# A change to a kernel

A Trainium2 kernel in raw Bass. Each change is traced through the code before it is run; then its result is given, and at the end why.

## The inputs

From the reference program:

~~~python
D_MODEL = 1024
BATCH = 1
SEQ = 512
DEPTH = 1
CHUNK = 64
RWKV_HEADS = 16
RWKV_HEAD_DIM = 64
RWKV_DIM = RWKV_HEADS * RWKV_HEAD_DIM
DECAY_LORA = 64
ICL_LORA = 64
GATE_LORA = 128
RWKV_COLS = 3 * RWKV_DIM + DECAY_LORA + ICL_LORA + GATE_LORA
RWKV_SPLITS = (RWKV_DIM, 2 * RWKV_DIM, 3 * RWKV_DIM, 3 * RWKV_DIM + DECAY_LORA, 3 * RWKV_DIM + DECAY_LORA + ICL_LORA)
GN_EPS = 64e-5
ATT_HQ = 16
ATT_HKV = 4
ATT_GROUP = ATT_HQ // ATT_HKV
ATT_DH = 64
WINDOW = 128
WINDOW_CHUNKS = WINDOW // CHUNK
Q_COLS = ATT_HQ * ATT_DH
KV_COLS = ATT_HKV * ATT_DH
QKV_COLS = Q_COLS + 2 * KV_COLS
N_BRANCH = 2
GATE_COLS = N_BRANCH * D_MODEL
IN_COLS = RWKV_COLS + QKV_COLS + GATE_COLS
D_FF = 2816
CONV_WIDTH = 3
RMS_EPS = 1e-6
NEG_INF = -1e30
kernel_name = 'hybrid_rwkv7_swa_sink_convffn'
_drawn_inputs = setup_inputs
def setup_inputs(seed: int = 0) -> dict:
    key = jax.random.key(seed)
    ks = jax.random.split(key, 32)
    f32 = jnp.float32
    L = DEPTH
    def nrm(k, shape, scale):
        return jax.random.normal(k, shape, f32) * scale
    return {
        'x': nrm(ks[0], (BATCH, SEQ, D_MODEL), 1.0),
        'norm1_g': 1.0 + nrm(ks[1], (L, D_MODEL), 0.05),
        'w_in': nrm(ks[2], (L, D_MODEL, IN_COLS), D_MODEL ** -0.5),
        'rwkv_mu': jax.random.uniform(ks[3], (L, RWKV_COLS), f32),
        'w0': jax.random.uniform(ks[4], (L, RWKV_DIM), f32, -6.0, 0.0),
        'w2': nrm(ks[5], (L, DECAY_LORA, RWKV_DIM), 0.1),
        'a0': nrm(ks[6], (L, RWKV_DIM), 0.5),
        'a2': nrm(ks[7], (L, ICL_LORA, RWKV_DIM), ICL_LORA ** -0.5),
        'g2': nrm(ks[8], (L, GATE_LORA, RWKV_DIM), GATE_LORA ** -0.5),
        'k_k': 0.85 + nrm(ks[9], (L, RWKV_DIM), 0.05),
        'k_a': 1.0 + nrm(ks[10], (L, RWKV_DIM), 0.05),
        'r_k': nrm(ks[11], (L, RWKV_HEADS, RWKV_HEAD_DIM), 0.1),
        'lnx_w': 1.0 + nrm(ks[12], (L, RWKV_DIM), 0.05),
        'lnx_b': nrm(ks[13], (L, RWKV_DIM), 0.02),
        'b_qkv': nrm(ks[14], (L, QKV_COLS), 0.02),
        'attn_sink': nrm(ks[15], (L, ATT_HQ), 1.0),
        'gate_b': nrm(ks[16], (L, GATE_COLS), 0.1),
        'w_proj_a': nrm(ks[17], (L, RWKV_DIM, D_MODEL), RWKV_DIM ** -0.5),
        'w_proj_b': nrm(ks[18], (L, Q_COLS, D_MODEL), Q_COLS ** -0.5),
        'w_out': nrm(ks[19], (L, D_MODEL, D_MODEL), D_MODEL ** -0.5),
        'norm2_g': 1.0 + nrm(ks[20], (L, D_MODEL), 0.05),
        'w_up': nrm(ks[21], (L, D_MODEL, 2 * D_FF), D_MODEL ** -0.5),
        'conv_w': nrm(ks[22], (L, CONV_WIDTH, 2 * D_FF), CONV_WIDTH ** -0.5),
        'conv_b': nrm(ks[23], (L, 2 * D_FF), 0.02),
        'w_down': nrm(ks[24], (L, D_FF, D_MODEL), D_FF ** -0.5),
        'normf_g': 1.0 + nrm(ks[25], (D_MODEL,), 0.05),
    }
def setup_inputs(seed=0):
    import zlib
    import numpy as np
    out = dict(_drawn_inputs(seed))
    spreads = {}
    factors = {'w2': 4.484,
     'k_k': 4.216,
     'k_a': 3.26,
     'lnx_w': 3.757,
     'lnx_b': 8.0,
     'b_qkv': 4.393,
     'attn_sink': 8.0,
     'gate_b': 4.425,
     'conv_b': 4.033}
    for name, (base, spread) in spreads.items():
        noise = np.random.default_rng([zlib.crc32(name.encode()), seed]).standard_normal(out[name].shape)
        drawn = base * np.exp(spread * noise) if base else spread * noise
        out[name] = __import__('jax').numpy.asarray(drawn.astype(out[name].dtype))
    for name, factor in factors.items():
        out[name] = (out[name] * factor).astype(out[name].dtype)
    return out
~~~

## The kernel

This version passes the check below. Parts that the changes do not touch are left out, as marked.

~~~python
from contextlib import ExitStack, contextmanager
import numpy as np
import concourse.bass as bass
from concourse import mybir
F32 = mybir.dt.float32
F32R = mybir.dt.float32r
F16 = mybir.dt.float16
U32 = mybir.dt.uint32
ALU = mybir.AluOpType
ACT = mybir.ActivationFunctionType
AX = mybir.AxisListType.X
P = 128
T = 512
D = 1024
KT = D // P
NT = T // P
C = 128
HD = 64
PAIRS = 8
DFF = 2816
FT = DFF // P
# ... lines 22 to 26 left out
RKV_TILES = 17
FILL_BANK = (7, 4, 7)
SCORE_BANK = (0, 1, 2, 3, 4, 5, 0, 1)
# ... lines 30 to 35 stand in the diff
FILL_V = N_GATE - N_FILL
N_DOWN = N_UP + 2 * FT
N_END = N_DOWN + FT
RESIDENT = FT - 4
LAST_COLS = (slice(0, 512), slice(512, 768), slice(768, 1024))
SEAM = 640
PARAMS, N_PAR = {}, 0
for _name, _n in (("g1", 8), ("gn2", 8), ("mu", 26), ("w0", 8), ("a0", 8), ("kk", 8), ("ka", 8),
                  ("rk", 8), ("lw", 8), ("lb", 8), ("bq", 12), ("bg", 16),
# ... lines 45 to 52 left out
        self.eng, self.sem, self.base, self.k = eng, sem, 0, 0
# ... lines 54 to 65 left out
def build(nc, x, norm1_g, w_in, rwkv_mu, w0, w2, a0, a2, g2, k_k, k_a, r_k, lnx_w, lnx_b,
          b_qkv, attn_sink, gate_b, w_proj_a, w_proj_b, w_out, norm2_g, w_up, conv_w,
          conv_b, w_down, normf_g, out):
    with ExitStack() as ctx:
        def sb(name, shape, dt=F32):
            return ctx.enter_context(nc.sbuf_tensor(name, shape, dt))
        def sem(name):
            return ctx.enter_context(nc.semaphore(name))
        ident = sb("ident", [P, P])
        ident16 = sb("ident16", [P, P], F16)
        headones = sb("headones", [P, P])
        headmean = sb("headmean", [P, P])
        meancols = sb("meancols", [P, P // NT])
        keycols = sb("keycols", [P, 2 * P // NT])
        krow = sb("krow", [P, P])
# ... lines 81 to 107 left out
        K = 1024
# ... lines 109 to 115 left out
            def take(name, shape, dt=F32):
                t = at(place[0], name, shape, dt)
                place[0] += size(shape, dt)
                assert place[0] <= end, name
                return t
            return take
        XHL, ZR, QR, KVR = 0, 32 * K, 80 * K, 96 * K
        WR = KVR + 2 * 2 * (T + AC) * 4
        xh = at(XHL, "xh", [P, KT, T], F32R)
        xl = at(XHL + 16 * K, "xl", [P, KT, T], F32R)
# ... lines 126 to 132 left out
        rows = at(QR + 4 * K, "rows", [P, 3, P])
        take = taker(WR, arena_bytes)
# ... lines 135 to 146 left out
        take = taker(PREP, arena_bytes)
# ... lines 148 to 152 left out
        bp = take("bp", [P, T])
        kp = take("kp", [P, T])
        shared = PREP + 20 * K + 32
# ... lines 156 to 162 stand in the diff
        take = taker(shared, shared + 10 * K)
        ysq = take("ysq", [P, T])
        q67 = at(shared + 2 * K, "q67", [P, 2, T])
        n1, v1, n2, yy = (take(name, [P, NT, 2, C], F16) for name in ("n1", "v1", "n2", "yy"))
        take = taker(QR, KVR)
# ... lines 168 to 172 left out
        zp = take("zp", [P, P])
# ... lines 174 to 185 stand in the diff
        ybl = at(ZR + 32 * K, "ybl", [P, KT, T], F32R)
# ... lines 187 to 206 left out
        whx = at(XHL + 16 * K, "whx", [P, 2, KT, P], F32R)
# ... lines 208 to 213 stand in the diff
        w_lo = sem("w_lo")
# ... lines 215 to 254 left out
        lora_ps = sem("lora_ps")
# ... lines 256 to 265 stand in the diff
        ops_ready = sem("ops_ready")
        kmod_ready = sem("kmod_ready")
        rk_product = sem("rk_product")
        rk_ready = sem("rk_ready")
# ... lines 270 to 297 left out
        var_ps = sem("var_ps")
        std_ready = sem("std_ready")
        std_ps = sem("std_ps")
        vex_ready = sem("vex_ready")
        rstd_ps = sem("rstd_ps")
        bonus_ps = sem("bonus_ps")
# ... lines 304 to 358 left out
        def _(sp):
            def load(n, b, pieces, reuse=True):
                if reuse:
                    sp.wait_ge(w_lo, n - 3)
                for dst, src in pieces:
                    sp.dma_start(dst, src).then_inc(loaded[b], 16)
# ... lines 365 to 377 left out
            for h in range(2):
                dst = rows[:, 0, h * HD:(h + 1) * HD]
                sp.dma_start(dst[o:o + 8], bqv[h]).then_inc(rows_in, 16)
                sp.dma_start(dst[o + 8:o + 10], bkv[0][h]).then_inc(rows_in, 16)
                sp.dma_start(dst[o + 10:o + 12], bkv[1][h]).then_inc(rows_in, 16)
# ... lines 383 to 415 left out
            with sp.Fori(0, FT // 2) as i:
                for u in range(4):
                    b = (2 + u) % RAW
                    src = w_up_v[:, :, (u % 2) * DFF:][:, :, bass.ts(i * 2 + u // 2, P)]
# ... lines 420 to 432 left out
        def _(pool):
# ... lines 434 to 447 left out
            for i in range(3):
                src = conv_w[0][i].rearrange("(n p) -> n p", p=P)
                dst = rows[(i % 2) * 44:(i % 2) * 44 + 44, 1 + i // 2, :]
                pool.dma_start(dst, src).then_inc(rows_in_pool, 16)
# ... lines 452 to 458 left out
            for b in range(2):
                for u in range(4):
                    g, ii = divmod(u, 2)
                    src = sv[b][g][ii:ii + 1].to_broadcast([HD, 2])
# ... lines 463 to 504 left out
            pool.dma_start(lora[0:HD, :], w2[0]).then_inc(misc_in, 16)
            pool.dma_start(lora[HD:P, :], a2[0]).then_inc(misc_in, 16)
            pool.dma_start(g2s[:, :], g2[0]).then_inc(misc_in, 16)
            def attention_out(c):
                pool.wait_ge(o_done, c + 1)
                cols = slice(c * AC, (c + 1) * AC)
                pool.dma_start(attn[:, :, cols], q[:, :, cols]).then_inc(q_stored, 16)
# ... lines 512 to 518 left out
            def bonus_product(n):
                pool.wait_ge(kmod_ready, n + 1)
                pool.wait_ge(ops_ready, n + 1)
                pool.tensor_tensor(z[:, n + 8, :], z[:, n, :], kmod[:, :], ALU.mult)\
                    .then_inc(rk_product, 1)
            def attention_back(i):
# ... lines 525 to 528 left out
                dst = qb[:, 2 * i:2 * i + 2, :] if i < 3 else q67[:, :, :]
                pool.dma_start(dst, attn[:, 2 * i:2 * i + 2, :]).then_inc(q_back[i], 16)
            for c in range(6):
                attention_out(c)
            pool.wait_ge(scores_ps, 16)
            pool.wait_ge(vwin_in, 8)
            chain(pool.memset(gb[:, :, :, :], 0.0))
            own = gb[:, :, :, 0:C].rearrange("p j h t -> p (j h) t")
# ... lines 537 to 549 stand in the diff
                    for i in range(3):
                        attention_back(i)
# ... lines 552 to 558 stand in the diff
            attention_back(3)
            for u in range(2):
# ... lines 561 to 582 left out
        def _(act):
            chain = Chain(act, act_chain)
            def split(n, b, hb, first=False):
# ... lines 586 to 588 left out
                act.activation(flat(whi[:, hb]), flat(raw[:, b]), ACT.Copy).then_inc(w_hi, 1)
            def split_down(u):
                n = N_DOWN + u
                dst = whx if u in (RESIDENT, RESIDENT + 1) else whi
# ... lines 593 to 605 left out
            for j in range(NT):
                if j == 2:
                    act.wait_ge(par_t, 1)
                    act.activation(par[:, 0:KT], ps[7][:, 0:KT], ACT.Copy).then_inc(g1_ready, 1)
# ... lines 610 to 612 left out
                if j:
                    lo = 0 if j == 1 else j
                    act.activation(stat[:, 4 + lo:5 + j], stat[:, lo:j + 1], ACT.Sqrt,
                                   scale=1.0 / D, bias=eps_col[:, 0:1]).then_inc(x_sq, 1)
            split(0, 0, 0, first=True)
            act.wait_ge(g1_ready, 1)
            for k in range(KT):
                act.wait_ge(x_t, k + 1)
                act.activation(xh[:, k, :], ps[k][:, :], ACT.Copy,
                               scale=col["g1"][:, k:k + 1]).then_inc(xh_ready, 1)
            split(1, 1, 1, first=True)
            act.wait_ge(par_t, 2)
            act.activation(par[:, KT:N_PAR], ps[7][:, KT:N_PAR], ACT.Copy).then_inc(par_ready, 1)
# ... lines 626 to 639 left out
            def biased(dst, n, bank, func, bias):
                act.wait_ge(slot_done, n + 1)
                act.activation(dst, ps[bank][:, :], func, bias=bias).then_inc(ps_free, 1)
# ... lines 643 to 650 left out
            def window(c):
                act.activation(qc[:, :, :], q[:, :, bass.ds(c * AC, AC)], ACT.Copy,
                               scale=HD ** -0.5).then_inc(win_in, 1)
# ... lines 654 to 656 left out
            def values_back(c):
                act.wait_ge(vtok_ps, c + 1)
                act.activation(vtok[:, :, :, :],
                               ps[4][:, 0:2 * P].rearrange("p (g h v) -> p g h v", g=2, h=2),
                               ACT.Copy).then_inc(vtok_ready, 1)
# ... lines 662 to 667 left out
            def pcol(name, n):
                o = PARAMS[name][0] + n
                return par[:, o:o + 1]
            def key_square(n):
                act.activation(ksq[:, n, :], z[:, n + 8, :], ACT.Square, scale=pcol("kk", n))\
                    .then_inc(sq_ready, 1)
# ... lines 674 to 682 stand in the diff
                               bias=whalf[:, n:n + 1]).then_inc(tanh_ready, 1)
            def rate_tanh(n, bank=5):
                act.wait_ge(lora_ps, n * 2 + 2)
                act.activation(t1[:, :], ps[bank][:, :], ACT.Tanh, scale=0.5,
                               bias=ahalf[:, n:n + 1]).then_inc(tanh_ready, 1)
            def exponentials_of(n):
# ... lines 689 to 691 left out
                act.activation(e[:, :, 0:1], cum[:, :, C // 2 - 1:C // 2], ACT.Exp, scale=-1.0)
                act.activation(em[:, :].unsqueeze(2), cum[:, :, C // 2 - 1:C // 2], ACT.Exp)
                act.activation(ei[:, :], t0[:, :], ACT.Exp, scale=-1.0).then_inc(exps_ready, 1)
                table(ACT.Sqrt)
            def norm_square(d):
                act.wait_ge(out_ps, 2 * d + 2)
                act.activation(ysq[:, :], ps[6][:, :], ACT.Square).then_inc(ysq_ready, 1)
                act.activation(ysb[:, :], ps[6][:, :], ACT.Copy, scale=pcol("lw", d))\
# ... lines 700 to 705 stand in the diff
            def fill_out(t):
                n, bank = N_FILL + t, FILL_BANK[t % 3]
                if t < FILL_V:
                    keep(z[:, RKV_TILES + t, :], n, bank, RKV_TILES + t)
# ... lines 710 to 714 left out
            def weights(n):
                split(n, n % RAW, n % HL)
            def token_copies(n):
# ... lines 718 to 720 left out
                act.activation(flat(btok), ps[3][:, :], ACT.Copy).then_inc(tok_ready, 1)
                act.wait_ge(tok_ps, n * 3 + 3)
                act.activation(flat(ktok), ps[1][:, :], ACT.Copy).then_inc(tok_ready, 1)
            def score_copy(n):
                act.wait_ge(g_ready, n * 8 + 4)
                act.activation(n1[:, :, :, :], gb[:, :, :, 0:C], ACT.Copy).then_inc(n1_ready, 1)
            def hi_part(dst, src, i):
                act.activation(flat(dst[:, 2 * i:2 * i + 2]), flat(src[:, 2 * i:2 * i + 2]),
                               ACT.Copy).then_inc(yh_ready, 1)
            def group(t, g):
                return t[:, 2 * g:2 * g + 2].rearrange("p j h t -> p (j h t)")
            def invert(n, d, following):
                def transposed(lv):
                    for g in range(2):
                        act.wait_ge(x_ps, n * (2 * LEVELS - 2) + (2 * lv + g - 1))
                        dst = high_half(group(xx, g), lv)
                        src = high_half(ps[2 * g + 1][:, :], lv)
                        act.activation(dst, src, ACT.Copy).then_inc(x_ready, 1)
                for lv in range(LEVELS):
                    if lv:
# ... lines 741 to 755 stand in the diff
                            decay_tanh(n + 1)
                transposed(LEVELS - 1)
                for g in range(2):
                    act.wait_ge(r_ps, n * 2 + g + 1)
                    act.activation(v1[:, 2 * g:2 * g + 2].rearrange("p j h t -> p (j h t)"),
                                   ps[2 * g][:, :], ACT.Copy).then_inc(r_ready, 1)
                if following:
                    rate_tanh(n + 1)
                    exponentials_of(n + 1)
            def rkv(t):
                n = N_RKV + t
                if t < RKV_TILES - 1:
                    weights(n + 2)
# ... lines 769 to 784 left out
            for t in range(RKV_TILES):
# ... lines 786 to 807 left out
                if t == RKV_TILES - 2:
                    act.wait_ge(consts, 3)
                    key_norm()
                    table(ACT.Tanh)
# ... lines 812 to 818 stand in the diff
            token_copies(0)
            invert(0, None, True)
            for n in range(1, PAIRS):
                following = n < PAIRS - 1
                weights(N_FILL + 3 * n)
                if not following:
# ... lines 825 to 831 left out
                weights(N_FILL + 3 * n + 1)
                token_copies(n)
                invert(n, n - 1, following)
            weights(N_PROJ + 1)
# ... lines 836 to 842 stand in the diff
            norm_square(PAIRS - 1)
# ... lines 844 to 846 left out
            weights(N_PROJ + 2)
            act.wait_ge(pair_done, PAIRS)
            act.activation(yah[:, 7, :], z[:, 7, :], ACT.Copy).then_inc(yh_ready, 1)
            def projections(i, first=False):
                for u in range(4):
# ... lines 852 to 858 left out
                    if u % 2:
                        act.wait_ge(mix_ready, m + 1)
                        act.activation(mh[:, bass.ds(m, 1), :], ta[:, u // 2, :].unsqueeze(1),
                                       ACT.Copy).then_inc(mh_ready, 1)
            def x1_turned(m):
                act.wait_ge(x1_t, m + 1)
                act.activation(x1[:, m, :], ps[4 + m % 2][:, :], ACT.Copy).then_inc(x1t_ready, 1)
# ... lines 866 to 868 left out
            for i in range(2):
                for u in range(4):
# ... lines 871 to 881 left out
                    act.activation(xnh[:, m, :], x1[:, m, :], ACT.Copy,
                                   scale=col["gn2"][:, m:m + 1]).then_inc(xnh_ready, 1)
# ... lines 884 to 889 left out
            act.activation(rs1[:, :], ps[3][:, :], ACT.Copy).then_inc(rs_ready, 1)
            for m in (KT - 2, KT - 1):
                x1_turned(m)
            with act.Fori(0, FT // 2) as i:
                for u in range(4):
# ... lines 895 to 898 left out
                    act.activation(c[:, :], sq1[:, u % 2, :], ACT.Identity,
                                   scale=par[:, bass.ds(j + (PARAMS["cw2"][0] + half), 1)],
# ... lines 901 to 930 left out
            act.activation(flat(ot)[:, SEAM:D], flat(ot)[:, SEAM:D], ACT.Copy,
                           scale=stat[:, 7 + NT:8 + NT]).then_inc(out_ready[1], 1)
        @block.vector
        def _(dve):
# ... lines 935 to 939 left out
            def lo_part(dst, src, hi, s, k):
                dve.tensor_tensor(dst, src, hi.bitcast(F32), ALU.subtract).then_inc(s, k)
            for i, (lo, hi) in enumerate(((0, 2), (2, 3), (3, 4))):
                dve.wait_ge(x_sq, i + 1)
                dve.reciprocal(stat[:, 8 + lo:8 + hi], stat[:, 4 + lo:4 + hi]).then_inc(x_inv, 1)
# ... lines 945 to 974 left out
            def maxima(c):
                mask = notfirst[:, bass.ds(c * AC, P)].unsqueeze(1).to_broadcast([P, 4, P])
                dve.wait_ge(scores_ps, 2 * c + 2)
                for half in range(2):
                    last = dve.tensor_tensor(sc[:, half:8:2, :],
# ... lines 980 to 994 left out
            def pcol(name, n):
                o = PARAMS[name][0] + n
                return par[:, o:o + 1]
            def tile(n):
                return z[:, n, :]
            def chunks(t):
                return t.rearrange("p (j t) -> p j t", t=C)
            def decays(n):
# ... lines 1003 to 1006 left out
                dve.tensor_tensor(chunks(t0[:, :]), chunks(wcum[:, :]),
                                  chunks(wcum[:, :])[:, :, C // 2 - 1:C // 2].to_broadcast(
                                      [P, NT, C]), ALU.subtract).then_inc(rel_ready, 1)
            def prepare(n):
# ... lines 1011 to 1017 stand in the diff
                    dve.wait_ge(tanh_ready, n * 2 + 2)
                    chain(dve.tensor_scalar(t1[:, :], t1[:, :], 0.5, 0.5, ALU.mult, ALU.add))
                def factor():
                    chain(dve.tensor_scalar(t2[:, :], t1[:, :], 1.0, pcol("ka", n), ALU.subtract,
# ... lines 1022 to 1042 left out
            def value_tokens(n):
# ... lines 1044 to 1046 left out
                chain(dve.tensor_reduce(vsum[:, :], ps[2][:, :].rearrange("p (u v) -> p u v", v=HD), AX,
                                        ALU.add))
                dve.scalar_tensor_tensor(vp[:, :, :].rearrange("p j (h v) -> p (j h) v", v=HD),
                                         vsum[:, :].unsqueeze(2).to_broadcast([P, 2 * NT, HD]),
                                         -1.0 / HD,
                                         ps[2][:, :].rearrange("p (u v) -> p u v", v=HD), ALU.mult,
                                         ALU.add).then_inc(vp_ready, 1)
            def spread(dst, src):
                return dve.tensor_copy(dst[:, :].rearrange("p (u v) -> p u v", v=HD),
                                       src[:, :].unsqueeze(2).to_broadcast([P, 2 * NT, HD]))
# ... lines 1057 to 1070 stand in the diff
                spread(ysq, ystd).then_inc(vex_ready, 1)
            def masked(n, f):
                j0, h = (f % 4) // 2 * 2, f % 2
                dst = (gb, gk)[f // 4][:, j0:j0 + 2, h, :]
# ... lines 1075 to 1078 left out
                dve.copy_predicated(dst, causal[:, :].bitcast(U32).unsqueeze(1)
                                    .to_broadcast([P, 2, 2 * C]),
# ... lines 1081 to 1089 stand in the diff
                chain(dve.tensor_tensor(ysb[:, :], ysb[:, :], ps[6][:, :], ALU.mult))
            def with_bonus(d):
                product = tile(d + 8) if d < PAIRS - 1 else bp[:, :]
                chain(dve.scalar_tensor_tensor(ysb[:, :], ysb[:, :], pcol("lb", d), product,
                                               ALU.add, ALU.add))
# ... lines 1095 to 1098 left out
            def weights(n):
                split(n, n % RAW, n % HL)
            def weights_half(n, half):
                ks = slice(half * KT // 2, (half + 1) * KT // 2)
                if half == 0:
                    dve.wait_ge(w_hi, n + 1)
                last = dve.tensor_tensor(flat(wlo[:, n % HL, ks]), flat(raw[:, n % RAW, ks]),
                                         flat(whi[:, n % HL, ks]).bitcast(F32), ALU.subtract)
                if half:
                    last.then_inc(w_lo, 1)
# ... lines 1109 to 1111 left out
            def invert(n, d, following):
                dve.wait_ge(rk_product, n + 1)
# ... lines 1114 to 1118 left out
                for lv in range(LEVELS):
                    for g in range(2):
# ... lines 1121 to 1129 left out
                        mask = low_half(level_mask[:, lv, :], lv).unsqueeze(1)\
                            .to_broadcast([P, 4, n_b, m])
# ... lines 1132 to 1141 left out
                                .then_inc(y_ready[g], 1)
# ... lines 1143 to 1158 stand in the diff
                if following:
# ... lines 1160 to 1187 left out
            def y_lo(t, i, order):
                dst, src, hi = ((yal, z, yah), (ybl, qb, ybh))[t]
# ... lines 1190 to 1203 left out
            for t in range(RKV_TILES):
# ... lines 1205 to 1215 left out
                        .then_inc(o_done, 1)
# ... lines 1217 to 1223 stand in the diff
            n = N_RKV + RKV_TILES - 1
            for piece in prep[:6]:
                piece()
            shift(z[:, RKV_TILES - 1, :], n, (RKV_TILES - 1) % 2, RKV_TILES - 1)
            for piece in prep[6:]:
                piece()
            weights(n + 2)
# ... lines 1231 to 1234 left out
            for n in range(1, PAIRS):
# ... lines 1236 to 1239 left out
                weights(N_FILL + 3 * n)
                fill_low(3 * n - 1)
                for f in range(6):
                    masked(n, f)
# ... lines 1244 to 1250 stand in the diff
                dve.wait_ge(yh_ready, order + 1)
                lo_part(dst, src, hi, yl_ready, 1)
            scan(PAIRS - 1, {("first",): [lambda: weights(N_PROJ + 1)],
                             (0, "u"): [lambda: add_bonus(PAIRS - 1)],
# ... lines 1255 to 1318 left out
            with chain.loop(FT // 2, 4) as i:
                for u in range(4):
                    n, j = i * 4 + N_UP + u, i * 2 + u // 2
                    c, src, half = (cg, cv)[u % 2], sq1[:, u % 2, :], (u % 2) * FT
# ... lines 1323 to 1357 left out
            def inverse(j):
                dve.wait_ge(y_rms, j + 1)
                dve.reciprocal(stat[:, 8 + j:9 + j], stat[:, 4 + j:5 + j]).then_inc(y_inv, 1)
# ... lines 1361 to 1394 left out
        def _(pe):
# ... lines 1396 to 1433 left out
            def product(n, hb, bank, hi, lo, kn=KT, first=True, last=True, tile_n=None, ready=None):
                pe.wait_ge(w_lo, n + 1)
                if first and tile_n is not None:
                    pe.wait_ge(ps_free, tile_n - 1)
                for k in range(kn):
                    if ready:
                        ready(k)
                    pe.matmul(ps[bank][:, :], whi[:, hb, k, :], hi(k), start=first and k == 0,
                              stop=False)
                    pe.matmul(ps[bank][:, :], whi[:, hb, k, :], lo(k), start=False, stop=False)
                    ins = pe.matmul(ps[bank][:, :], wlo[:, hb, k, :], hi(k), start=False,
                                    stop=last and k == kn - 1)
                ins.then_inc(slot_done, 1)
            pe.wait_ge(consts, 1)
            pe.wait_ge(g1_in, 16)
            pe.transpose(ps[7][:, 0:KT], rows[0:KT, 0, :], ident[0:KT, 0:KT]).then_inc(par_t, 1)
# ... lines 1450 to 1459 left out
            def xs(t):
                return lambda k: t[:, k, :]
            product(0, 0, 0, xs(xh), xs(xl), ready=lambda k: pe.wait_ge(xl_ready, k + 1))
# ... lines 1463 to 1484 left out
            def values(c):
                pe.wait_ge(vwin_in, c + 1)
                for g in range(2):
                    ins = pe.transpose(ps[4][:, g * P:(g + 1) * P], vc[:, g, :], ident[:, :])
# ... lines 1489 to 1491 left out
            for u in range(4):
                if u == 3:
                    attention_scores(0)
                product(N_QKV + 8 + u, u % 2, u % 2, xs(xh), xs(xl), tile_n=N_QKV + 8 + u)
            L2 = 2 * LEVELS - 2
            def small_products(n, banks=(6, 5)):
                cols = slice(n * P, (n + 1) * P)
                for h in range(2):
# ... lines 1500 to 1510 stand in the diff
                    ins = pe.transpose(ps[bank][:, j * P:(j + 1) * P], src[:, j * P:(j + 1) * P],
                                       ident[:, :])
                return ins
            def key_sums():
                pe.wait_ge(sq_ready, PAIRS)
                for n in range(PAIRS):
                    o = 2 * PAIRS * 2 - 2 - 2 * n
                    for j in range(NT):
                        r = j * (P // NT)
                        ins = pe.matmul(ps[2][r:r + P // NT, 0:C], keycols[:, o:o + P // NT],
# ... lines 1521 to 1532 stand in the diff
            def bonus(d, bank=5):
                pe.wait_ge(rk_product, d + 1)
                pe.wait_ge(rk_ready, d + 1)
                pe.matmul(ps[bank][:, :], rkones[:, :], z[:, d + 8, :], start=True, stop=True)\
                    .then_inc(bonus_ps, 1)
            def gate(d, bank=5):
                pe.matmul(ps[bank][:, :], g2s[:, d * P:(d + 1) * P], lora_g_in[:, :], start=True,
                          stop=True).then_inc(gmul_ps, 1)
# ... lines 1541 to 1547 stand in the diff
            def scores(n, d, fill):
                pe.wait_ge(ops_ready, n + 1)
                if n == 0:
                    pe.wait_ge(ps_free, N_FILL)
                for f in range(0, 8, 2):
                    src, j0 = (bp, kp)[f // 4], f % 4
                    if f == 6:
                        pe.wait_ge(g_ready, n * 8 + 2)
                    for j in range(j0, j0 + 2):
                        for h in range(2):
                            hs = slice(h * HD, (h + 1) * HD)
                            ins = pe.matmul(ps[SCORE_BANK[f + h]][:, (j - j0) * 2 * C:
                                                                  (j - j0 + 1) * 2 * C],
                                            src[hs, j * C:(j + 1) * C], ar[hs, 1 - n % 2, j, :],
# ... lines 1562 to 1564 left out
                if d is not None:
                    norm_var(d)
                fill("scores")
                if d is not None:
                    turned_var(d)
                pe.wait_ge(g_ready, n * 8 + 3)
                turned(2, z[:, n + 16, :]).then_inc(tok_ps, 1)
                pe.wait_ge(g_ready, n * 8 + 4)
                turned(3, bp).then_inc(tok_ps, 1)
                if d is not None:
                    deviations(d)
# ... lines 1576 to 1583 stand in the diff
                        pe.wait_ge(y_start, n * 2 + g + 1)
                    else:
# ... lines 1586 to 1592 left out
                    return ins
                pe.wait_ge(n1_ready, n + 1)
# ... lines 1595 to 1602 stand in the diff
                        if lv == 0:
                            if g == 1:
# ... lines 1605 to 1635 left out
                                            start=True, stop=True)
                        ins.then_inc(y_ps, 1)
# ... lines 1638 to 1644 stand in the diff
                for g in range(2):
# ... lines 1646 to 1653 left out
                pe.wait_ge(ps_free, N_FILL + 3 * n + 2)
                for h in range(2):
                    hs = slice(h * HD, (h + 1) * HD)
# ... lines 1657 to 1668 left out
            def scan(d, fill):
# ... lines 1670 to 1684 left out
                for j in range(NT):
# ... lines 1686 to 1696 left out
                    if j < NT - 1:
                        if j:
                            pe.matmul(sb_, ident[:, :], stm[:, j % 2, :], start=True, stop=False)
# ... lines 1700 to 1711 left out
                    else:
# ... lines 1713 to 1720 stand in the diff
            FILL_FIRST = {"scores": 1, "centred": 1, "tokens": 1, (0, "masks"): 1, (1, "masks"): 1,
                          (1, "update"): 1, (2, "update"): 1, (3, "masks"): 1, (4, "masks"): 1,
                          (4, "update"): 1, (5, "masks"): 1, (5, "update"): 1, (6, "masks"): 1,
                          (6, "update"): 1, "remainder": 1, "inverse": 2}
            SCAN_FIRST = {(1, "state"): 1}
            FILL_LAST = {"tokens": 1, (0, "masks"): 2, (1, "masks"): 1, (1, "update"): 1,
                         (2, "masks"): 1, (2, "update"): 1, (3, "masks"): 1, (4, "masks"): 2,
                         (4, "update"): 1, (5, "masks"): 1, (5, "update"): 1, (6, "masks"): 1,
                         (6, "update"): 1, "remainder": 1, "inverse": 2}
            class Filler:
                def __init__(self):
                    self.t = -1
                    self.following()
                def following(self):
# ... lines 1735 to 1754 left out
            for t in range(RKV_TILES):
# ... lines 1756 to 1767 left out
                if t - 1 in CHUNK_TILE:
# ... lines 1769 to 1772 left out
                    for u in range(8):
# ... lines 1774 to 1777 left out
                        hs = slice(half * HD, (half + 1) * HD)
# ... lines 1779 to 1784 left out
                if t == RKV_TILES - 2:
                    pe.wait_ge(consts, 3)
                    pe.wait_ge(misc_in, 16 * 11)
# ... lines 1788 to 1805 stand in the diff
                invert(n, n - 1, n < PAIRS - 1, by(FILL if n < PAIRS - 1 else FILL_LAST))
            assert filler.t == 23 and tb.m == 12
            pe.wait_ge(xf_ready, 2 * PAIRS)
            bonus(PAIRS - 1, 2)
# ... lines 1810 to 1918 left out
def kernel(**inputs):
# ... lines 1920 to 1923 left out
    for name in _INS:
        a = np.ascontiguousarray(inputs[name])
        arrays[f"in_{name}"] = a
        args.append(nc.dram_tensor(f"in_{name}", a.shape, mybir.dt.from_np(a.dtype),
                                   kind="ExternalInput").ap())
# ... lines 1929 to 1931 left out
~~~

## The check

Each version is built for the chip and then run in the instruction-level simulator with its race detector on. The run must end, and the outputs must be finite and agree with the reference within bounds. A version can fail by a data race, a semaphore race, a deadlock, NaN or inf, wrong values, a read of memory that it has not written, or a refusal by the build. The simulator fills memory that was never written with NaN and refuses most reads of bytes that still belong to an earlier tile.

## Change 1, to the kernel above

~~~diff
--- before.py
+++ after.py
@@ -30,6 +30,7 @@
 WARM = 24
 HALF_EXP = float(-0.5 * np.exp(-0.5))
 NEG = -1e30
+KEY0 = 2 * PAIRS * 2 - 2
 RAW, HL = 4, 2
 N_AUX, N_QKV, N_RKV, N_GATE, N_PROJ, N_OUT, N_UP = 0, 2, 14, 38, 54, 70, 78
 N_FILL = N_RKV + RKV_TILES
@@ -156,7 +157,6 @@
         assert shared >= PREP + 4 * (3 * T + NT * (C + 1) + 4 * NT * C + 2 * T)
         take = taker(shared, arena_bytes)
         kqn, kkn, kmod, t1, ei = (take(name, [P, T]) for name in ("kqn", "kkn", "kmod", "t1", "ei"))
-        knorm = take("knorm", [P, NT, 2 * PAIRS])
         ystd = take("ystd", [P, 2 * NT])
         em = take("em", [P, NT])
         carry = take("carry", [P, 2, NT])
@@ -174,12 +174,14 @@
         yrow = take("yrow", [P, P])
         stm = take("stm", [P, 2, P])
         rkones = take("rkones", [P, P])
+        brow = take("brow", [P, P])
         take = taker(KVR, PREP)
         gb = take("gb", [P, NT, 2, 2 * C])
         gst = take("gst", [P, 2, T])
         xx = take("xx", [P, NT, 2, C], F16)
         ysb = take("ysb", [P, T])
         gk = take("gk", [P, NT, 2, 2 * C])
+        rkcols = take("rkcols", [P, P // NT])
         yah = at(XHL, "yah", [P, KT, T], F32R)
         yal = at(XHL + 16 * K, "yal", [P, KT, T], F32R)
         ybh = at(ZR + 16 * K, "ybh", [P, KT, T], F32R)
@@ -208,6 +210,8 @@
         wlx = at(XHL + 24 * K, "wlx", [P, 2, KT, P], F32R)
         gates = nc.dram_tensor("gates_scratch", (16, P, T), F32, kind="Internal").ap()
         attn = nc.dram_tensor("attn_scratch", (P, KT, T), F32, kind="Internal").ap()
+        key_rows = nc.dram_tensor("key_scratch", (P, P), F32, kind="Internal").ap()
+        bonus_rows = nc.dram_tensor("bonus_scratch", (P, P), F32, kind="Internal").ap()
         ps = [ctx.enter_context(nc.psum_tensor(f"ps{b}", [P, T], F32)) for b in range(8)]
         loaded = [sem(f"loaded{b}") for b in range(RAW)]
         w_hi = sem("w_hi")
@@ -256,10 +260,11 @@
         sq_ready = sem("sq_ready")
         ss_ps = sem("ss_ps")
         norm_ready = sem("norm_ready")
-        norm_ps = sem("norm_ps")
-        kex_ready = sem("kex_ready")
-        kn_ps = sem("kn_ps")
-        kqn_ready = sem("kqn_ready")
+        krow_ready = sem("krow_ready")
+        krow_stored = sem("krow_stored")
+        kqn_in = sem("kqn_in")
+        brow_stored = sem("brow_stored")
+        bonus_in = sem("bonus_in")
         tanh_ready = sem("tanh_ready")
         rel_ready = sem("rel_ready")
         exps_ready = sem("exps_ready")
@@ -537,13 +542,32 @@
             pool.affine_select(out=own, in_=own, compare_op=ALU.not_equal, fill=-1.0, base=0,
                                pattern=[[0, 2 * NT], [-1, C]], channel_multiplier=1)\
                 .then_inc(cleared, 1)
-            for c in (6, 7):
-                attention_out(c)
+            def by_head(rows, c):
+                return rows.rearrange("(j c) t -> c j t", j=NT)[c:c + 1].to_broadcast([HD, NT, P])
+            def key_norms_in(n):
+                for h in range(2):
+                    pool.dma_start(kqn[h * HD:(h + 1) * HD, :].rearrange("p (j t) -> p j t", j=NT),
+                                   by_head(key_rows, 2 * n + h)).then_inc(kqn_in, 16)
+            def bonus_back(d):
+                pool.wait_ge(std_ready, d + 1)
+                pool.dma_start(bonus_rows, brow[:, :]).then_inc(brow_stored, 16)
+                pool.wait_ge(brow_stored, 16 * (d + 1))
+                for h in range(2):
+                    pool.dma_start(z[h * HD:(h + 1) * HD, d + 8, :]
+                                   .rearrange("p (j t) -> p j t", j=NT),
+                                   by_head(bonus_rows, h)).then_inc(bonus_in, 16)
+            attention_out(6)
+            pool.wait_ge(krow_ready, 1)
+            pool.dma_start(key_rows, krow[:, :]).then_inc(krow_stored, 16)
+            pool.wait_ge(krow_stored, 16)
+            key_norms_in(0)
+            attention_out(7)
             pool.wait_ge(ops_ready, 1)
             pool.memset(gk[:, :, :, :], 0.0).then_inc(cleared, 1)
             bonus_product(0)
             pool.wait_ge(q_stored, 16 * 8)
             pool.memset(zp[:, :], 0.0).then_inc(cleared, 1)
+            key_norms_in(1)
             remainder(0)
             for n in range(1, PAIRS):
                 if n == PAIRS - 1:
@@ -552,7 +576,11 @@
                 bonus_product(n)
                 if 3 * n - 1 >= FILL_V:
                     gate_out(3 * n - 1 - FILL_V)
+                bonus_back(n - 1)
                 remainder(n)
+                if n < PAIRS - 1:
+                    pool.wait_ge(rstd_ps, n)
+                    key_norms_in(n + 1)
                 for t in (3 * n, 3 * n + 1):
                     if t >= FILL_V:
                         gate_out(t - FILL_V)
@@ -674,9 +702,6 @@
             def key_norm():
                 act.wait_ge(ss_ps, 1)
                 act.activation(krow[:, :], ps[2][:, 0:P], ACT.Sqrt).then_inc(norm_ready, 1)
-            def key_norm_back(n, bank=6):
-                act.wait_ge(kn_ps, n + 1)
-                act.activation(kqn[:, :], ps[bank][:, :], ACT.Copy).then_inc(kqn_ready, 1)
             def decay_tanh(n, bank=6):
                 act.wait_ge(lora_ps, n * 2 + 1)
                 act.activation(t0[:, :], ps[bank][:, :], ACT.Tanh, scale=0.5,
@@ -700,6 +725,8 @@
                     .then_inc(y_scaled, 1)
             def deviation(d):
                 act.wait_ge(var_ps, d + 1)
+                if d < PAIRS - 1:
+                    act.activation(brow[:, :], ps[6][:, P:2 * P], ACT.Copy)
                 act.activation(yrow[:, :], ps[6][:, 0:P], ACT.Sqrt, bias=eps_col[:, 1:2])\
                     .then_inc(std_ready, 1)
             og = PARAMS["bg"][0]
@@ -741,15 +768,15 @@
                         if lv > 1:
                             transposed(lv - 1)
                     if lv == 2:
-                        act.activation(rkones[:, :], headones[:, :], ACT.Copy, scale=pcol("rk", n))\
+                        dst, src = (rkcols, keycols[:, KEY0:KEY0 + P // NT]) if following else \
+                            (rkones, headones[:, :])
+                        act.activation(dst[:, :], src, ACT.Copy, scale=pcol("rk", n))\
                             .then_inc(rk_ready, 1)
                     if lv == 2 and following:
                         table(ACT.Tanh)
                     if lv == 3:
                         fill_out(3 * n)
                         weights(N_FILL + 3 * n + 2)
-                    if lv == 5 and following:
-                        key_norm_back(n + 1)
                     if lv == 6:
                         fill_out(3 * n + 1)
                         if following:
@@ -812,7 +839,6 @@
                     decay_tanh(0, 3)
                     rate_tanh(0, 4)
                 if t == RKV_TILES - 1:
-                    key_norm_back(0, 2)
                     exponentials_of(0)
                 rkv(t)
             score_copy(0)
@@ -836,7 +862,7 @@
             for i in range(3):
                 hi_part(yah, z, i)
             act.wait_ge(q_back[3], 16)
-            act.wait_ge(bonus_ps, PAIRS)
+            act.wait_ge(bonus_ps, 1)
             act.wait_ge(pair_done, PAIRS - 1)
             act.activation(flat(ybh[:, 6:8]), flat(q67), ACT.Copy).then_inc(yh_ready, 1)
             act.activation(yah[:, 6, :], z[:, 6, :], ACT.Copy).then_inc(yh_ready, 1)
@@ -1011,7 +1037,7 @@
                 r_p, k_p = tile(n), tile(n + 8)
                 par2 = n % 2
                 def key():
-                    dve.wait_ge(kqn_ready, n + 1)
+                    dve.wait_ge(kqn_in, 32 * (n + 1))
                     dve.scalar_tensor_tensor(kkn[:, :], k_p, pcol("kk", n), kqn[:, :], ALU.mult,
                                              ALU.mult)
                 def rates():
@@ -1057,14 +1083,9 @@
             def by_token(t):
                 return t.rearrange("p (j h) -> p j h", j=NT)[:, :, 0:2]
             def key_factors():
-                dve.wait_ge(norm_ps, 1)
-                sums = ps[2][:, P:2 * P].rearrange("p (j h) -> p j h", j=NT)[:, :, 0:2 * PAIRS]
-                chain(dve.tensor_scalar(knorm[:, :, :], sums, 1e-12, None, ALU.max))
-                chain(dve.reciprocal(knorm[:, :, :], knorm[:, :, :]))
-            def key_norms(n):
-                dve.tensor_copy(kqn[:, :].rearrange("p (j h v) -> p j h v", j=NT, h=2),
-                                knorm[:, :, 2 * n:2 * n + 2].unsqueeze(3)
-                                .to_broadcast([P, NT, 2, HD])).then_inc(kex_ready, 1)
+                dve.wait_ge(norm_ready, 1)
+                chain(dve.tensor_scalar(krow[:, :], krow[:, :], 1e-12, None, ALU.max))
+                dve.reciprocal(krow[:, :], krow[:, :]).then_inc(krow_ready, 1)
             def deviations(d):
                 dve.wait_ge(std_ps, d + 1)
                 chain(dve.reciprocal(by_token(ystd[:, :]), by_token(ps[6][:, P:2 * P])))
@@ -1081,9 +1102,12 @@
                                     ps[SCORE_BANK[f]][:, :].rearrange("p (j t) -> p j t", j=2))\
                     .then_inc(g_ready, 1)
             def add_bonus(d):
-                dve.wait_ge(bonus_ps, d + 1)
-                dst, bank = (tile(d + 8), 5) if d < PAIRS - 1 else (bp[:, :], 2)
-                chain(dve.tensor_tensor(dst, tile(d + 16), ps[bank][:, :], ALU.mult))
+                if d < PAIRS - 1:
+                    dve.wait_ge(bonus_in, 32 * (d + 1))
+                    chain(dve.tensor_tensor(tile(d + 8), tile(d + 16), tile(d + 8), ALU.mult))
+                else:
+                    dve.wait_ge(bonus_ps, 1)
+                    chain(dve.tensor_tensor(bp[:, :], tile(d + 16), ps[2][:, :], ALU.mult))
             def scaled_output(d):
                 dve.wait_ge(rstd_ps, d + 1)
                 dve.wait_ge(y_scaled, d + 1)
@@ -1143,16 +1167,19 @@
                     if lv in (1, 2) and d is not None:
                         weights_half(N_FILL + 3 * n + 1, lv - 1)
                     if lv == 2 and d is not None:
-                        add_bonus(d)
-                    if lv == 3 and d is not None:
-                        with_bonus(d)
+                        scaled_output(d)
                     if lv == 3:
-                        if following:
-                            key_norms(n + 1)
+                        if d is not None:
+                            add_bonus(d)
                         fill_low(3 * n)
                     if lv == 4:
-                        weights(N_FILL + 3 * n + 2)
+                        if d is None:
+                            weights(N_FILL + 2)
+                        else:
+                            with_bonus(d)
+                            weights_half(N_FILL + 3 * n + 2, 0)
                     if lv == 5 and d is not None:
+                        weights_half(N_FILL + 3 * n + 2, 1)
                         gated(d)
                     if lv == 6:
                         fill_low(3 * n + 1)
@@ -1217,7 +1244,6 @@
                 if t == RKV_TILES - 2:
                     dve.wait_ge(consts, 3)
                     key_factors()
-                    key_norms(0)
                     decays(0)
                 if t < RKV_TILES - 1:
                     rkv(t)
@@ -1244,7 +1270,6 @@
                 deviations(n - 1)
                 for f in range(6, 8):
                     masked(n, f)
-                scaled_output(n - 1)
                 value_tokens(n)
                 invert(n, n - 1, n < PAIRS - 1)
             def y_lo_of(dst, src, hi, order):
@@ -1500,11 +1525,11 @@
                     hs = slice(h * HD, (h + 1) * HD)
                     pe.matmul(ps[banks[h]][:, :], lora[hs, cols], lora_in[hs, :], start=True,
                               stop=True).then_inc(lora_ps, 1)
-            def by_row(bank, src, sums):
+            def by_row(bank, src, sums, o=0):
                 for j in range(NT):
                     r = j * (P // NT)
-                    ins = pe.matmul(ps[bank][r:r + P // NT, 0:C], sums, src[:, j * C:(j + 1) * C],
-                                    start=True, stop=True)
+                    ins = pe.matmul(ps[bank][r:r + P // NT, o:o + C], sums,
+                                    src[:, j * C:(j + 1) * C], start=True, stop=True)
                 return ins
             def turned(bank, src):
                 for j in range(NT):
@@ -1521,12 +1546,6 @@
                                         ksq[:, n, j * C:(j + 1) * C], start=n == 0,
                                         stop=n == PAIRS - 1)
                 ins.then_inc(ss_ps, 1)
-            def turned_sums():
-                pe.wait_ge(norm_ready, 1)
-                pe.transpose(ps[2][:, P:2 * P], krow[:, :], ident[:, :]).then_inc(norm_ps, 1)
-            def key_norms(n, bank=6):
-                pe.wait_ge(kex_ready, n + 1)
-                turned(bank, kqn).then_inc(kn_ps, 1)
             def deviations(d):
                 pe.wait_ge(vex_ready, d + 1)
                 turned(6, ysq).then_inc(rstd_ps, 1)
@@ -1541,7 +1560,12 @@
             def norm_var(d):
                 pe.wait_ge(ysq_ready, d + 1)
                 pe.wait_ge(y_scaled, d + 1)
-                by_row(6, ysq, meancols[:, :]).then_inc(var_ps, 1)
+                last = by_row(6, ysq, meancols[:, :])
+                if d < PAIRS - 1:
+                    pe.wait_ge(rk_product, d + 1)
+                    pe.wait_ge(rk_ready, d + 1)
+                    last = by_row(6, z[:, d + 8, :], rkcols[:, :], P)
+                last.then_inc(var_ps, 1)
             def turned_var(d):
                 pe.wait_ge(std_ready, d + 1)
                 pe.transpose(ps[6][:, P:2 * P], yrow[:, :], ident[:, :]).then_inc(std_ps, 1)
@@ -1576,8 +1600,6 @@
                 fill("centred")
                 pe.wait_ge(g_ready, n * 8 + 8)
                 turned(1, kp).then_inc(tok_ps, 1)
-                if d is not None:
-                    bonus(d)
             def invert(n, d, following, fill):
                 def y_written(g, lv):
                     if lv == 1:
@@ -1595,8 +1617,6 @@
                 for lv in range(LEVELS):
                     if lv == 4 and d is not None:
                         gate(d)
-                    if lv == 5 and following:
-                        key_norms(n + 1)
                     if lv == 0:
                         fill("tokens")
                     for g in range(2):
@@ -1638,7 +1658,6 @@
                     if lv == 6 and following:
                         if d is not None:
                             pe.wait_ge(pair_done, n)
-                        pe.wait_ge(kqn_ready, n + 2)
                         small_products(n + 1)
                     fill((lv, "update"))
                 pe.wait_ge(n2_ready, n + 1)
@@ -1713,8 +1732,8 @@
                         output(j, "vsu")
             SLOT_A = {"scores": 1, "centred": 1, "tokens": 1, (0, "masks"): 2, (1, "masks"): 1,
                       (1, "update"): 1, (2, "masks"): 1}
-            SLOT_C = {(2, "update"): 1, (3, "masks"): 1, (4, "masks"): 2, (5, "masks"): 2,
-                      (5, "update"): 1, (6, "masks"): 1}
+            SLOT_C = {(2, "update"): 1, (3, "masks"): 1, (4, "masks"): 1, (4, "update"): 1,
+                      (5, "masks"): 2, (5, "update"): 1, (6, "masks"): 1}
             SLOT_B = {"remainder": 2, "inverse": 2, (1, "state"): 1, (2, "state"): 1,
                       (3, "state"): 1, "output": 1}
             FILL = {**SLOT_A, **SLOT_C, **SLOT_B}
@@ -1788,18 +1807,13 @@
                     pe.wait_ge(vtok_ready, 8)
                     key_sums()
                     small_products(0, (3, 4))
-                if t == RKV_TILES - 1:
-                    key_norms(0, 2)
-                product(n, t % 2, t % 2, xs(xh), xs(xl), tile_n=n,
-                        ready=(lambda k: turned_sums() if k == 4 else None)
-                        if t == RKV_TILES - 2 else None)
+                product(n, t % 2, t % 2, xs(xh), xs(xl), tile_n=n)
             pe.wait_ge(o_done, 8)
             filler(6)
             scores(0, None, by(FILL_FIRST))
             invert(0, None, True, by(FILL_FIRST))
             for n in range(1, PAIRS):
                 pe.wait_ge(xf_ready, n * 2)
-                pe.wait_ge(kqn_ready, n + 1)
                 pe.wait_ge(tanh_ready, n * 2 + 2)
                 scan(n - 1, by(FILL if n > 1 else SCAN_FIRST))
                 scores(n, n - 1, by(FILL))
~~~

### Trace

1. Hunks in order:
- KEY0 = 30. `knorm` is dropped, so `ystd`, `em` and `carry` move down 256 bytes. `brow` (512 bytes a partition) joins the QR taker and `rkcols` (128 bytes) the KVR taker. There are two new DRAM scratches, key_scratch and bonus_scratch.
- Semaphores: four removed, five added.
- Pool: `key_norms_in`, `bonus_back`, and `attention_out(7)` moved later.
- ACT: `key_norm_back` gone; `deviation` also copies bank 6 columns 128:256 to `brow`; the rk scaling goes to `rkcols`, or to `rkones` for the last pair.
- DVE: `key` waits `kqn_in`; `key_factors` works in `krow`; `scaled_output`, `add_bonus`, `with_bonus` and one weight split move between levels.
- PE: `by_row` takes a column offset; `turned_sums`, `key_norms` and most `bonus` calls are gone; one fill moves in SLOT_C.

2. Are the row indices right? `key_sums` uses `o = 30 - 2n` and slices 32 columns, so head h of pair n lands on row 32j + 2n + h when the ones sit in columns 30 and 31. `by_head(key_rows, 2 * n + h)` picks row 32j + c, which matches. `keycols[:, 30:62]` is the n = 0 slice, so `rkcols` puts the bonus of head h on row 32j + h, which `by_head(bonus_rows, h)` reads. Rows 16 to 31 of each block hold sums of zero; the max with 1e-12 makes them 1e12 after the reciprocal: finite and never fetched.

3. Is `krow` ordered? ACT writes it with `norm_ready`; DVE waits 1, chains the max, and the reciprocal increments `krow_ready`. Pool waits, stores, waits `krow_stored` 16, then loads. The Trainium skill's DMA engines page says only a completion wait orders a DMA that reads another's output; that wait is present.

4. `kqn` is the first take at `shared`, and `ysq` is the first take of the other taker at `shared`: same 2 KiB. Can a norm DMA land on a live `ysq`?
- n = 0: before pair 0, no `ysq`.
- n = 1: after `pool.wait_ge(ops_ready, 1)`, so `key(0)` has read `kqn`, and no `norm_square` has run.
- Middle, loading pair 4 in trip n = 3: `pool.wait_ge(rstd_ps, 3)` means `turned(6, ysq)` of d = 2 is done. PE passed `ops_ready` 4 in `scores(3)` first, so `key(3)` is done too.
- Last, trip 6 loads pair 7 after `rstd_ps` 6.
The later overwrite by `norm_square(n)` against `key(n+1)`'s read has the same positions as before. Every alias is covered.

5. Can `kqn_in` be met early? Each pair adds 32 and DVE waits 32(n+1). The next pair's DMAs start only after `ops_ready` for the previous pair, which follows that wait. No mixed count exists.

6. Bank 6 in `norm_var`: `out` is read by two activations, and PE waits `ysq_ready` and `y_scaled`. Two `start=True` groups share each quadrant, at columns 0:128 and 128:256. The PSUM page says `first_mm` clears bits, not data, and neither group accumulates further. All 128 partitions are written in both halves, so `brow` copies no stale bytes. `turned_var` overwrites 128:256 only after `std_ready`.

7. `std_ready` sits on the `yrow` activation, after the unmarked `brow` copy. Does it cover the copy? The skill states ScalarE's queue is strict FIFO. The printed `exponentials_of` has the same shape, with `e` and `em` written before the single `exps_ready`. The increment stands behind the copy.

8. Is `brow` reused too early? `deviation(d)` rewrites it; the store of d-1 ends at `brow_stored` 16d. `rk_product` d+1 does not prove this, as `bonus_product(d)` precedes `bonus_back(d-1)`. Another path: DVE waits `bonus_in` 32d in `add_bonus(d-1)`, then `gated`, then `pair_done` d, which PE waits at level 6 of `invert(d)` (`pe.wait_ge(pair_done, n)`), before `norm_var(d)` and `var_ps`. For d = 1 and d = 6 `following` holds. The same path orders the bonus_scratch rewrite after its previous reads.

9. `z[:, d+8]` is overwritten by the bonus DMA. Its PE read is `by_row(..., P)`, before `var_ps`, then ACT, `std_ready`, Pool. DVE waits 32(d+1), multiplies SBUF by SBUF, and chains. Tile 14 later becomes `ybh[6]`; ACT waits `pair_done` 7, and `bonus_ps` 1 covers tile 15, whose single bonus goes to bank 2.

10. `rkcols`: ACT rewrites it in `invert(n)` after `deviation(n-1)` waited `var_ps` n, which covers PE's read; PE waits `rk_ready`. Pair 7 writes `rkones`, read by `bonus(7, 2)` after `rk_ready` 8. Operands are float32 on both sides.

11. Removed waits. `kqn_ready` guarded banks 6 and 2. At level 6 `small_products(n+1)` writes 6 and 5: `pair_done` n follows the late `scaled_output` (6) and `gated` (5). For n = 0 nothing of a previous pair is in bank 6, and bank 5's score read is behind `g_ready` 8. Bank 2's sums are read before `norm_ready`, which leads through Pool and `key(0)` to `ops_ready` 1, awaited by `scores(0)`. `gate(d)` in bank 5 follows the masked reads, since PE waited `g_ready` 8n+8.

12. Deadlock? `key(0)` runs after DVE's tile loop, so every `o_done` and `krow_ready` has been issued; Pool gets through `attention_out(6)`. In trip n, `bonus_back(n-1)` waits only `std_ready` n, produced in `scores(n)`; DVE needs it at level 3 of `invert(n)`. Before it come `bonus_product(n)`, which DVE already awaits on entering `invert`, a `gate_out` of tile 3n-1, whose fill ends in `scan(n-1)`, and in trip 7 `attention_back(i)` for i = 0 to 2. The bodies of `remainder` and `gate_out` are left out.

13. Fill schedule: SLOT_C stays 1+1+1+1+2+1+1 = 8. Tile 3n+2 has `w_lo` now at level 5; its first PE use is "remainder", after the levels, or (6, "update") in FILL_LAST. DVE's level 5 needs no later PE level, so no cycle forms. ACT's `weights` at level 3 supplies `w_hi` ahead of level 4.

14. Space: KVR holds 8+4+2+2+8 = 24 KiB, now plus 128 bytes; PREP and the other QR names are left out, so neither total can be formed.

15. No printed line breaks an ordering. The riskiest new access is the reuse of `brow` and its scratch, closed by `pe.wait_ge(pair_done, n)`; next is `kqn` over `ysq`, closed by `pool.wait_ge(rstd_ps, n)`. What remains is the unseen space assert and hidden waits. The forecast is a pass.

Verdict before the run: it passes the check (chance of passing: 77 in 100).

### Result

The version passed the check.

## Why change 1 passed

A near version failed with a data race:

~~~text
RaceCondition: Single-core race (core 0)
WRITE(kqn_77) without proper synchronization with prior op READ(ysq_85) which is PE instruction #1410, but this WRITE is only synchronized with PE instructions through #1397. The current op is SDMA packets on SWDGE queue 0 (qPoolDynamic) engines 0,1,2,3,4,5,6,7,8,9,10,11,12,13,14,15 (#35 on engine 0).
Prior Instruction I-6027 :  PE Matmult wait:S[vex_ready]>=1 out=[dt.float32@ps6_set:[[512, 128], [1, 128]]] in=[dt.float32@ident_set:[[128, 128], [1, 128]], dt.float32@ysq_85_set:[[512, 128], [1, 128]]] start_tensor_calc=True stop_tensor_calc=True is_transpose=True tile_size=(128, 128) tile_position=(0, 0) 
[cut]
~~~

From that version to this one:

~~~diff
--- before.py
+++ after.py
@@ -580,5 +580,5 @@
                 remainder(n)
                 if n < PAIRS - 1:
-                    pool.wait_ge(var_ps, n)
+                    pool.wait_ge(rstd_ps, n)
                     key_norms_in(n + 1)
                 for t in (3 * n, 3 * n + 1):
~~~

The place easiest to break is the reuse of `kqn`. `kqn` and `ysq` are each the first take at `shared`, so they are the same 2 KiB per partition, and a Pool DMA now fills `kqn` through `key_norms_in`.

`ysq` is used twice per pair. ACT squares into it and PE sums it, which leads to `var_ps`. DVE then refills it with `spread(ysq, ystd).then_inc(vex_ready, 1)`, and PE reads it again in `turned(6, ysq).then_inc(rstd_ps, 1)`.

The near version waited `pool.wait_ge(var_ps, n)`, which covers only the first use. Its message names that second read: a PE instruction with `is_transpose=True` and `wait:S[vex_ready]>=1`, #1410, while the write to `kqn_77` is ordered only through PE #1397. That fits `key_norms_in(2)` in trip 1 (likely; the message does not give the trip).

The passing line is `pool.wait_ge(rstd_ps, n)`. Its increment sits on the last of the four transposes. The Trainium skill's TensorE page says matmuls start and complete in program order, and a transpose is a matmul in transpose mode, so all four reads are over.

The deciding rule, that the wait must cover the last reader of the shared bytes, comes from the code and the message. Neither version's behaviour on a chip was run.

The trace in hindsight. Step 4 decided it: it found the shared bytes and closed the reuse with `rstd_ps`, counted correctly at trips 3 and 6. It did not say that an earlier signal such as `var_ps` would be too early, and step 15 ranked this access second.

Step 12 is false in "waits only std_ready n": `bonus_back` also waits `brow_stored` at 16(d+1), which is 16n there. That is its own store, so no cycle follows. Step 13 is false for n = 0: there `d` is None, so the split stays at level 4 as `weights(N_FILL + 2)`, and the step never looks at `FILL_FIRST`.

Step 4's "same positions as before" rested on left-out DVE call sites, step 8 on the left-out body of `gated`, and steps 12 and 13 on the left-out fill order. Step 7 took strict FIFO as completion order. The pass settles these, and step 14's open space totals, for the build and simulator only.

To carry over. When a DMA is made to refill a buffer that shares its bytes with another, list every use of the other name in the cycle, including a refill and second read, and check that the wait covers the last reader.
